# A change to a kernel

A Trainium2 kernel in raw Bass for eight cores. Each change is traced through the code before it is run; then its result is given, and at the end why.

## The inputs

From the reference program:

~~~python
D_MODEL = 1024
BATCH = 8
SEQ = 2048
DEPTH = 2
DEC_BATCH = 128
DEC_SEQ = 1
N_EVEN = (DEPTH + 1) // 2
N_ODD = DEPTH // 2
GLA_HEADS = 4
GLA_DK = D_MODEL // 2 // GLA_HEADS
GLA_DV = D_MODEL // GLA_HEADS
GLA_QK_WIDTH = GLA_HEADS * GLA_DK
GLA_V_WIDTH = GLA_HEADS * GLA_DV
GATE_RANK = 16
GATE_TEMP = 16.0
GLA_CHUNK = 64
SCONV_WIDTH = D_MODEL
SCONV_K = 3
CCONV_WIDTH = D_MODEL
CCONV_K = 31
RMS_EPS = 1e-6
LN_EPS = 1e-5
EVEN_SPLITS = (GLA_QK_WIDTH, GLA_QK_WIDTH, GLA_V_WIDTH, GLA_V_WIDTH, GATE_RANK,
               SCONV_WIDTH, SCONV_WIDTH, SCONV_WIDTH, SCONV_WIDTH)
EVEN_PROJ = sum(EVEN_SPLITS)
EVEN_MIX_WIDTH = GLA_V_WIDTH + SCONV_WIDTH
def setup_inputs(seed: int = 0) -> dict:
    key = jax.random.key(seed)
    ks = jax.random.split(key, 24)
    def nrm(k, shape, s):
        return jax.random.normal(k, shape, jnp.float32) * s
    return {
        'x_prompt': nrm(ks[0], (BATCH, SEQ, D_MODEL), 1.0),
        'x_sample': nrm(ks[1], (DEC_BATCH, DEC_SEQ, D_MODEL), 1.0),
        'state_gla': nrm(ks[2], (N_EVEN, DEC_BATCH, GLA_HEADS, GLA_DK, GLA_DV), 1.0),
        'state_sconv': nrm(ks[3], (N_EVEN, DEC_BATCH, SCONV_K - 1, SCONV_WIDTH), 1.0),
        'state_cconv': nrm(ks[4], (N_ODD, DEC_BATCH, CCONV_K - 1, CCONV_WIDTH), 0.5),
        'norm_g': 1.0 + nrm(ks[5], (DEPTH, D_MODEL), 0.02),
        'w_in_a': nrm(ks[6], (N_EVEN, D_MODEL, EVEN_PROJ), D_MODEL ** -0.5),
        'w_gate_up': nrm(ks[7], (N_EVEN, GATE_RANK, GLA_QK_WIDTH), GATE_RANK ** -0.5),
        'b_gate_up': nrm(ks[8], (N_EVEN, GLA_QK_WIDTH), 0.1),
        'gla_norm_g': 1.0 + nrm(ks[9], (N_EVEN, GLA_DV), 0.02),
        'w_sconv': nrm(ks[10], (N_EVEN, SCONV_K, SCONV_WIDTH), SCONV_K ** -0.5),
        'w_out_a': nrm(ks[11], (N_EVEN, EVEN_MIX_WIDTH, D_MODEL), EVEN_MIX_WIDTH ** -0.5),
        'w_in_c': nrm(ks[12], (N_ODD, D_MODEL, 3 * CCONV_WIDTH), D_MODEL ** -0.5),
        'b_in_c': nrm(ks[13], (N_ODD, 3 * CCONV_WIDTH), 0.02),
        'w_dwconv': nrm(ks[14], (N_ODD, CCONV_K, CCONV_WIDTH), CCONV_K ** -0.5),
        'b_dwconv': nrm(ks[15], (N_ODD, CCONV_WIDTH), 0.02),
        'ln_g': 1.0 + nrm(ks[16], (N_ODD, CCONV_WIDTH), 0.02),
        'ln_b': nrm(ks[17], (N_ODD, CCONV_WIDTH), 0.02),
        'w_out_c': nrm(ks[18], (N_ODD, CCONV_WIDTH, D_MODEL), CCONV_WIDTH ** -0.5),
        'b_out_c': nrm(ks[19], (N_ODD, D_MODEL), 0.02),
        'final_norm_g': 1.0 + nrm(ks[20], (D_MODEL,), 0.02),
    }
~~~

## The kernel

This version passes the check below. Parts that the changes do not touch are left out, as marked.

~~~python
import numpy as np
import ml_dtypes
from contextlib import ExitStack
import concourse.bass as bass
import concourse.mybir as mybir
from concourse.bass_utils import run_bass_kernel_spmd
F32 = mybir.dt.float32
BF16 = mybir.dt.bfloat16
AF = mybir.ActivationFunctionType
ALU = mybir.AluOpType
RMS_EPS = 1e-6
LN_EPS = 1e-5
NCORES = 8
NS = 16
TOK = 2048
# ... lines 16 to 35 left out
SMALLS = [("g0T", [128, 8]), ("g1T", [128, 8]), ("glaT", [128, 8]), ("wsT", [128, 8, 3]), ("wdT", [128, 8, 31]),
          ("bdw", [128, 8]), ("bdwg", [128, 32]), ("lng", [128, 8]), ("lnb", [128, 8]), ("binc", [128, 24])]
XTILES = [[0, 1, 2, 3], [4, 5, 6], [7, 8, 9], [10, 11, 12], [13, 14, 15, 16]]
class PsumUses:
    def __init__(self):
        self.count = [0] * 8
        self.of = {}
    def take(self, key, b):
        self.count[b] += 1
        self.of[key] = (b, self.count[b])
def build_nc():
    nc = bass.Bass("TRN2", target_bir_lowering=False)
    pe, dve, act, pool, sp = nc.tensor, nc.vector, nc.scalar, nc.gpsimd, nc.sync
    es = ExitStack()
    D = {}
    for name, shape, dt in IN_SPECS:
        D[name] = nc.dram_tensor(name, shape, dt, kind="ExternalInput").ap()
    for name, shape, dt in OUT_SPECS:
        D[name] = nc.dram_tensor(name, shape, dt, kind="ExternalOutput").ap()
    x1d = nc.dram_tensor("x1d", [TOK + NS, 1024], F32, kind="Internal").ap()
    ud = nc.dram_tensor("ud", [8, 128, 4, 512], BF16, kind="Internal").ap()
    yd = nc.dram_tensor("yd", [128, 8, 4, 512], F32, kind="Internal").ap()
    sems = {}
    def S(name):
        if name not in sems:
            sems[name] = es.enter_context(nc.semaphore(name))
        return sems[name]
    def sb(name, shape, dt, stack=None):
        return (stack or es).enter_context(nc.sbuf_tensor("sb_" + name, list(shape), dt))
# ... lines 65 to 76 left out
    Wab = [rr[:, c * 1024:(c + 1) * 1024].bitcast(BF16).rearrange("p (k g n) -> p k g n", k=8, g=2) for c in range(8)]
    Wz = rr[:, 8 * 1024:12 * 1024].bitcast(BF16).rearrange("p (c k n) -> p c k n", c=8, k=8)
    Woc = rr[:, 12 * 1024:16 * 1024].bitcast(BF16).rearrange("p (k n) -> p k n", k=8)
    fgbc = rr[:, 16 * 1024:17 * 1024]
    xo = [rr[:, i * 1024:(i + 1) * 1024] for i in range(8)]
# ... lines 82 to 90 left out
    sm = {nm: sb("c_" + nm, shp, F32) for nm, shp in SMALLS}
# ... lines 92 to 94 left out
    ssq2 = sb("ssq2", [128, 20], F32)
# ... lines 96 to 103 left out
    hT = sb("hT", [128, 8, TOK + NS], BF16)
# ... lines 105 to 160 left out
    qkp = xn1[:NS, :].bitcast(F32)
# ... lines 162 to 164 left out
    boutb = sb("boutb", [1, 1024], BF16, esC)
    row = sb("row", [128, 4, 128], F32, esC)
# ... lines 167 to 169 left out
    ysw = sb("ysw", [128, 8, 16], F32, esC)
    yss2 = sb("yss2", [128, 8, 2, 16], BF16, esC)
    ycTs = sb("ycTs", [128, 8, 16], BF16, esC)
    szs = sb("szs", [128, 8, 16], F32, esC)
# ... lines 174 to 177 left out
    scct = sb("scct", [128, 8, 16, 30], F32, esC1)
    ystage = [sb("ystage%d" % i, [128, 4, 512], F32, esC1) for i in range(2)]
# ... lines 180 to 182 left out
    X = [sb("X%d" % i, [128, 4, 520], BF16, esC1) for i in range(2)]
    uc = [sb("uc%d" % i, [128, 4, 512], BF16, esC1) for i in range(2)]
    sg = [sb("sg%d" % i, [128, 416], F32, esC1) for i in range(2)]
    esC1.close()
    esC2 = ExitStack()
    szc = [sb("szc%d" % i, [128, 512], F32, esC2) for i in range(8)]
    ycT = [sb("ycT%d" % i, [128, 8, 512], BF16, esC2) for i in range(2)]
# ... lines 190 to 200 stand in the diff
    n8 = [0]
    def r8(key):
        U.take(key, n8[0] % 8)
        n8[0] += 1
    def p1_steps():
        for b in range(5):
# ... lines 207 to 224 left out
    def r5(key):
        U.take(key, n5[0] % 5)
# ... lines 227 to 230 left out
    for t in range(16):
# ... lines 232 to 242 left out
        if t == 0:
            U.take("ob", 7)
# ... lines 245 to 251 left out
        U.take(("o0", t), 5)
        U.take(("o1", t), 6)
# ... lines 254 to 261 left out
        r5(("g0", t))
# ... lines 263 to 265 left out
        if t == 9:
            r5(("g0", 16))
            r5(("g1", 16))
# ... lines 269 to 274 left out
        r5(("g1", t))
# ... lines 276 to 281 left out
    for st in range(9):
        for b in range(5):
            if st == 0 and b == 0:
                U.take(("h1", 14), 4)
            if st == 0 and b == 2:
                U.take(("h1", 15), 5)
            if st < 8:
                U.take(("ca", st, b), 2 * ((5 * st + b) % 2))
                U.take(("cg", st, b), 2 * ((5 * st + b) % 2) + 1)
            if st > 0 and b < 4:
                U.take(("cy", 4 * st - 4 + b), 4 + b % 2)
    U.take("st0", 6)
    U.take("st1", 7)
    nz = [0]
# ... lines 296 to 324 stand in the diff
    full = [S("bank%d_full" % b) for b in range(8)]
    read = [S("bank%d_read" % b) for b in range(8)]
    def bk(key):
        return banks[U.of[key][0]]
    def bkb(key):
        return banks[U.of[key][0]][:].bitcast(BF16)
    def is_full(key):
        b, n = U.of[key]
        return full[b], n
    def is_read(key):
        b, n = U.of[key]
        return read[b], n
    def is_free(key):
        b, n = U.of[key]
        return read[b], n - 1
    def fills(key):
        return full[U.of[key][0]], 1
    def reads_out(key):
        return read[U.of[key][0]], 1
    def col0(t):
        return TOK if t == 16 else t * 128
    def nt(t):
        return NS if t == 16 else 128
# ... lines 348 to 351 left out
        sp.dma_start(out=xr[t % 3][:nt(t), :], in_=src).then_inc(S("x0_in%d" % (t % 3)), 16)
    def sp_x(t):
        if t >= 2:
            sp.wait_ge(S("x1_row%d" % (t % 2)), 32 * (t // 2))
            sp.wait_ge(S("dve_xn1"), t - 1)
        sp.dma_start(out=xt[t % 2][:], in_=D["x"][t * 128:(t + 1) * 128, :]).then_inc(S("x1_row%d" % (t % 2)), 16)
    def sp_A():
        for t in range(3):
            sp_x0(t)
        sp.dma_start(out=identb[:], in_=D["c_identb"]).then_inc(S("identb_in"), 16)
        for nm, _ in SMALLS:
            sp.dma_start(out=sm[nm][:], in_=D[nm]).then_inc(S("smalls_in"), 16)
        for t in range(3, 17):
            sp_x0(t)
        sp.dma_start(out=identf[:], in_=D["c_identf"]).then_inc(S("consts_in"), 16)
        sp.dma_start(out=trif[:], in_=D["c_trif"]).then_inc(S("consts_in"), 16)
        sp.dma_start(out=eye32[:], in_=D["c_eye32"]).then_inc(S("consts_in"), 16)
        sp.dma_start(out=phase[:], in_=D["c_phase"]).then_inc(S("consts_in"), 16)
        sp.dma_start(out=ssct[:], in_=D["ssct"]).then_inc(S("ssct_in"), 16)
        sp.dma_start(out=D["scs"][:, 0, :], in_=D["ssc"][:, 1, :]).then_inc(S("out_scs"), 16)
# ... lines 372 to 376 left out
        sp.dma_start(out=D["scs"][:, 1, :], in_=usT).then_inc(S("out_scs"), 16)
        sp.wait_ge(*is_read(("up", 0)))
        sp.dma_start(out=D["scp"].rearrange("j (c p) -> (j c) p", p=128), in_=ustT[:]).then_inc(S("out_scs"), 16)
        for t in range(16):
            for n in range(2):
                sp.wait_ge(*is_read(("out%d" % n, t)))
            sp.dma_start(out=x1d[t * 128:(t + 1) * 128, :], in_=xt[t % 2][:]).then_inc(S("x1_row%d" % (t % 2)), 16)
            if t < 14:
                sp_x(t + 2)
        sp.wait_ge(S("act_Sfin"), 4)
        sp.dma_start(out=D["glap"].rearrange("h d v -> d h v"), in_=Sfin).then_inc(S("out_glap"), 16)
    def rows(base, b, p):
        return base[512 * b:512 * (b + 1), :].rearrange("(i p) d -> p i d", p=4)[p]
    def sp_C():
# ... lines 391 to 456 stand in the diff
            sp.wait_ge(S("dve_dd"), 4 * (L - 3) + 4)
        sp.dma_start(out=ybl[L % 3][:].rearrange("k c (p n) -> k (c p) n", p=4),
                     in_=yd[:, 4 * h:4 * h + 4, :, 128 * b:128 * (b + 1)].rearrange("k c p n -> k (c p) n")).then_inc(S("yb_in%d" % (L % 3)), 16)
    def pool_wsc(c):
        if c >= 3:
            for nm in ("hb", "gc", "zb", "gb"):
# ... lines 463 to 468 left out
    def pool_A():
# ... lines 470 to 489 left out
            pool.dma_start(out=D["glas"][j // 2, 2 * (j % 2):2 * (j % 2) + 2].rearrange("h d v -> d h v"), in_=s0b[j % 4]).then_inc(S("s0_dma%d" % (j % 4)), 16)
            if j < 28:
                pool_s0(j + 4)
        pool.wait_ge(S("dve_oms"), 2)
        pool.dma_start(out=x1s, in_=D["xs"]).then_inc(S("xs_row"), 16)
# ... lines 495 to 529 stand in the diff
                pool.wait_ge(*is_read(("cz", b, c)))
                pool.tensor_tensor(out=ycT[b % 2][:, c, :], in0=sl[k % 2][:], in1=szc[c][:], op=ALU.mult).then_inc(S("pool_ycT"), 1)
        for i in range(4):
            pool.wait_ge(S("s0_dma%d" % i), 32 * 8)
    def pe_xT(t):
        n = nt(t)
        pe.wait_ge(S("dve_xn"), t + 1)
        pe.wait_ge(*is_free(("xT", t)))
        tv = bkb(("xT", t))
        for kc in range(8):
            mm = pe.transpose(tv[:, kc * n:(kc + 1) * n], xn0[t % 3][:n, kc * 128:(kc + 1) * 128], identb[:n, :n])
        mm.then_inc(*fills(("xT", t)))
    def pe_piece(c, b):
# ... lines 543 to 548 left out
        for nm, g in (("hb", 0), ("gc", 2), ("zb", 3), ("gb", 1)):
            key = ("P" + nm, c, b)
            pe.wait_ge(*is_free(key))
            for kc in range(8):
                mm = pe.matmul(bk(key)[:, :n], Wsc[c % 3][:, kc, g, :], hT[:, kc, 416 * b:416 * b + n], start=(kc == 0), stop=(kc == 7))
            mm.then_inc(*fills(key))
# ... lines 555 to 561 left out
    def pe_low(t):
# ... lines 563 to 566 left out
        pe.wait_ge(*is_free(("a", t)))
        for kc in range(8):
            mm = pe.matmul(bk(("a", t))[:16, :nt(t)], Wga[:, kc, :], hT[:, kc, col0(t):col0(t) + nt(t)], start=(kc == 0), stop=(kc == 7))
        mm.then_inc(*fills(("a", t)))
    def pe_la(t):
        pe.wait_ge(*is_read(("a", t)))
        pe.wait_ge(*is_free(("la", t)))
        pe.matmul(bk(("la", t))[:nt(t), :], aaug[0:17, :nt(t)], wgu[0:17, :], start=True, stop=True).then_inc(*fills(("la", t)))
    def pe_b(t):
        pe.wait_ge(*is_read(("la", t)))
        pe.wait_ge(*is_free(("b", t)))
        pe.matmul(bk(("b", t))[:], trib16[:], la[:], start=True, stop=True).then_inc(*fills(("b", t)))
        pe.wait_ge(*is_free(("bl", t)))
        for h in range(4):
            mm = pe.matmul(bk(("bl", t))[:, h:h + 1], la[:, h * 128:(h + 1) * 128], neg16[:, 0:1], start=True, stop=True)
        mm.then_inc(*fills(("bl", t)))
    def pe_proj(t, nm):
        if t in (0, 16):
            pe.wait_ge(S("w_in_" + nm[0]), 16)
        pe.wait_ge(*is_free((nm, t)))
        for kc in range(8):
            mm = pe.matmul(bk((nm, t))[:nt(t), :], hT[:, kc, col0(t):col0(t) + nt(t)], WG[nm][:, kc, :], start=(kc == 0), stop=(kc == 7))
        mm.then_inc(*fills((nm, t)))
# ... lines 590 to 639 left out
        for kc in range(8):
# ... lines 641 to 657 left out
        for kc in range(8):
# ... lines 659 to 669 left out
        for kc in range(8):
# ... lines 671 to 718 left out
        for half in range(2):
# ... lines 720 to 791 left out
    def pe_conv(g):
# ... lines 793 to 798 left out
        pe.wait_ge(*is_free(key))
        for m in range(9):
            mm = pe.matmul(bk(key)[:], Wcv[g % 8][:, m, :], X[c % 2][:, g % 4, 8 - m:520 - m], start=(m == 0), stop=(m == 8))
        mm.then_inc(*fills(key))
    def pe_stat(g):
        if g == 0:
            pe.wait_ge(*is_free("st0"))
            pe.wait_ge(*is_free("st1"))
        pe.wait_ge(S("dve_yst"), g + 1)
        pe.wait_ge(*is_read(("cy", g)))
        for i in range(2):
            mm = pe.matmul(bk("st%d" % i)[:], phase[:], yst[g % 2][:, i, :], start=(g == 0), stop=(g == 31))
            if g == 31:
                mm.then_inc(*fills("st%d" % i))
        if g < 31:
            mm.then_inc(S("pe_stat"), 1)
    def pe_z(b, c):
        key = ("cz", b, c)
        if b == 0 and c == 0:
            pe.wait_ge(S("wz_in"), 16 * 8)
        pe.wait_ge(*is_free(key))
        for kc in range(8):
            mm = pe.matmul(bk(key)[:], Wz[:, c, kc, :], hT[:, kc, 512 * b:512 * (b + 1)], start=(kc == 0), stop=(kc == 7))
        mm.then_inc(*fills(key))
    def pe_bc(b):
        if b == 0:
            pe.wait_ge(S("row_in"), 16)
            pe.wait_ge(S("act_rsl"), 1)
            pe.wait_ge(*is_free(("brs", 0)))
            pe.wait_ge(*is_free(("bnm", 0)))
        else:
            pe.wait_ge(S("dve_t2"), 8 * b)
        for key, src in ((("brs", b), rsl), (("bnm", b), nmr)):
            for p in range(4):
                mm = pe.matmul(bk(key)[:, 128 * p:128 * (p + 1)], row[:, p, :], src[:, 128 * b:128 * (b + 1)], start=True, stop=True)
            mm.then_inc(*fills(key))
    def pe_cout(key, lhs, n, ntok):
        pe.wait_ge(*is_free(key))
        pe.matmul(bk(key)[:ntok, :], onesb[0:1, :ntok], boutb[0:1, n * 512:(n + 1) * 512], start=True, stop=False)
        for c in range(8):
            mm = pe.matmul(bk(key)[:ntok, :], lhs[:, c, :], Woc[:, c, n * 512:(n + 1) * 512], start=False, stop=(c == 7))
        mm.then_inc(*fills(key))
    def pe_C():
        for c in range(9):
# ... lines 843 to 847 left out
            if c == 8:
                for i in range(4):
                    pe_z(0, i)
# ... lines 851 to 854 left out
                    pe_stat(g - 1)
        pe.wait_ge(S("dve_yss2"), 2)
        pe.wait_ge(*is_free("sts"))
        for c in range(8):
            mm = pe.matmul(bk("sts")[:, 0:32], onesdiv[:], yss2[:, c].rearrange("p a s -> p (a s)"), start=(c == 0), stop=(c == 7))
# ... lines 860 to 877 stand in the diff
                    pe.wait_ge(S("dve_ufs"), 8)
                    pe.wait_ge(S("dve_ufl"), 8)
                    pe.wait_ge(*is_free(("cT", i)))
# ... lines 881 to 898 stand in the diff
        if t >= 3:
            act.wait_ge(*is_full(("xT", t - 3)))
        act.activation(out=xn0[t % 3][:n, :], in_=xr[t % 3][:n, :], func=AF.Square, accum_out=ssq0[:n, t:t + 1]).then_inc(S("act_xsq"), 1)
        act.wait_ge(S("act_xsq"), t + 1)
        act.activation(out=rstd0[:n, t:t + 1], in_=ssq0[:n, t:t + 1], func=AF.Ln, scale=1.0 / 1024, bias=eps_r[:n, 0:1]).then_inc(S("act_xln"), 1)
        act.wait_ge(S("act_xln"), t + 1)
        act.activation(out=rstd0[:n, t:t + 1], in_=rstd0[:n, t:t + 1], func=AF.Exp, scale=-0.5).then_inc(S("act_xrs"), 1)
    def act_piece(c, b):
# ... lines 907 to 911 left out
        act.copy(out=hbs[k % 2][:, :n], in_=bk(("Phb", c, b))[:, :n]).then_inc(*reads_out(("Phb", c, b)))
        act.wait_ge(*is_full(("Pzb", c, b)))
        act.activation(out=szb[k % 2][:, :n], in_=bk(("Pzb", c, b))[:, :n], func=AF.Silu).then_inc(*reads_out(("Pzb", c, b)))
        act.wait_ge(*is_read(("Pgc", c, b)))
        act.activation(out=tb[k % 2][:, :n], in_=ub[k % 2][:, 2:2 + n], func=AF.Copy, scale=sm["wsT"][:, c, 2:3]).then_inc(S("act_t"), 1)
# ... lines 917 to 940 left out
    def act_v(t, n):
        key = ("v%d" % n, t)
        dst = vS if t == 16 else vbf[t % 2]
        act.wait_ge(*is_full(key))
        act.copy(out=dst[:nt(t), n * 512:(n + 1) * 512], in_=bk(key)[:nt(t), :]).then_inc(*reads_out(key))
# ... lines 946 to 972 left out
    def act_g(t, n):
# ... lines 974 to 978 left out
        dst = sgs[:, n * 512:(n + 1) * 512] if t == 16 else sgh[n][:]
# ... lines 980 to 984 left out
        act.copy(out=snr[:, j % 2, :], in_=s0r[:, j % 4, :]).then_inc(S("act_s0f"), 1)
    def act_x1(t):
        n = nt(t)
        src, jk = (x1s, oms) if t == 16 else (xt[t % 2], xn1)
        no = t if t < 12 else 12 if t == 16 else t + 1
        for half in range(2):
# ... lines 991 to 1000 left out
    def act_P2():
# ... lines 1002 to 1004 left out
        act.activation(out=aS, in_=bk(("la", 16))[:NS, :], func=AF.Exp, scale=-1.0 / 16).then_inc(*reads_out(("la", 16)))
# ... lines 1006 to 1010 left out
        act.copy(out=aT[:].rearrange("p h s -> p (h s)"), in_=bk(("pt", 16))[:, 0:64]).then_inc(*reads_out(("pt", 16)))
        act.wait_ge(*is_full(("pt2", 16)))
        act.copy(out=qT[:].rearrange("p h s -> p (h s)"), in_=bkb(("pt2", 16))[:, 0:64]).then_inc(*reads_out(("pt2", 16)))
# ... lines 1014 to 1017 left out
        for half in range(2):
            act.wait_ge(*is_full(("us", half)))
            act.copy(out=usT[:, half * 512:(half + 1) * 512], in_=bk(("us", half))[:16, :]).then_inc(*reads_out(("us", half)))
        act.wait_ge(*is_full(("up", 0)))
        act.copy(out=ustT[:], in_=bk(("up", 0))[:16, 0:128]).then_inc(*reads_out(("up", 0)))
# ... lines 1023 to 1053 left out
    def act_z(b, c):
        key = ("cz", b, c)
        act.wait_ge(*is_full(key))
        if b == 0 and c == 7:
            act.wait_ge(S("y_out0"), 64 * 4)
        if b > 0:
            act.wait_ge(S("pool_ycT"), 8 * b - 8 + c + 1)
        act.activation(out=szc[c][:].rearrange("k (p n) -> k p n", p=4), in_=bk(key)[:].rearrange("k (n p) -> k p n", p=4), func=AF.Silu,
                       bias=sm["binc"][:, 16 + c:17 + c]).then_inc(*reads_out(key))
    def act_sl(b, c):
        k = 8 * b + c
        act.wait_ge(S("dve_t2"), k + 1)
# ... lines 1066 to 1078 stand in the diff
        act.activation(out=rstd2[:n, q0:q1], in_=rstd2[:n, q0:q1], func=AF.Exp, scale=-0.5).then_inc(S("act_r2"), 1)
    def act_C():
        for c in range(9):
            for b in range(5):
                if c < 8:
                    k = 5 * c + b
                    n = 400 if b == 4 else 416
                    act.wait_ge(*is_full(("cg", c, b)))
                    if k >= 2:
                        act.wait_ge(*is_read(("ca", (k - 2) // 5, (k - 2) % 5)))
                    act.activation(out=sg[k % 2][:, :n], in_=bk(("cg", c, b))[:, :n], func=AF.Sigmoid, bias=sm["binc"][:, 8 + c:9 + c]).then_inc(*reads_out(("cg", c, b)))
            if c == 8:
                for i in range(4):
                    act_z(0, i)
            if c > 0:
                for b in range(4):
                    g = 4 * c - 4 + b
                    act.wait_ge(*is_full(("cy", g)))
                    if b == 0 and c >= 3:
                        act.wait_ge(S("y_out%d" % ((c - 1) % 2)), 64 * ((c - 1) // 2))
                    act.activation(out=ystage[(c - 1) % 2][:, b, :], in_=bk(("cy", g))[:], func=AF.Identity, bias=sm["bdwg"][:, g:g + 1]).then_inc(S("act_yc"), 1)
                    if g >= 2:
                        act.wait_ge(S("pe_stat"), g - 1)
                    act.activation(out=yst[g % 2][:, 1, :], in_=bk(("cy", g))[:], func=AF.Square, bias=sm["bdwg"][:, g:g + 1]).then_inc(*reads_out(("cy", g)))
        act.wait_ge(*is_full("sts"))
        act.activation(out=rsl[:, 512:528], in_=bk("sts")[:, 0:16], func=AF.Square).then_inc(S("act_msq"), 1)
        act.wait_ge(*is_full("st0"))
        act.activation(out=rsl[:, 0:512], in_=bk("st0")[:], func=AF.Square).then_inc(S("act_msq"), 1)
        act.wait_ge(S("dve_var"), 1)
        act.wait_ge(*is_read("st1"))
        act.activation(out=var[:], in_=var[:], func=AF.Ln, bias=eps_l[:, 0:1]).then_inc(S("act_vln"), 1)
        act.wait_ge(S("act_vln"), 1)
# ... lines 1111 to 1141 stand in the diff
        dve.tensor_scalar(out=xn0[t % 3][:n, :], in0=xr[t % 3][:n, :], scalar1=rstd0[:n, t:t + 1], scalar2=None, op0=ALU.mult).then_inc(S("dve_xn"), 1)
    def dve_hT(t):
        n = nt(t)
        dve.wait_ge(*is_full(("xT", t)))
        dve.tensor_tensor(out=hT[:, :, col0(t):col0(t) + n], in0=bkb(("xT", t))[:, 0:8 * n].rearrange("p (k t) -> p k t", k=8),
                          in1=sm["g0T"][:].rearrange("p (k o) -> p k o", o=1).broadcast_to([128, 8, n]), op=ALU.mult).then_inc(*reads_out(("xT", t)))
    def dve_piece(c, b):
# ... lines 1149 to 1156 left out
        dve.tensor_tensor(out=u[:, 2:2 + n], in0=bk(("Pgc", c, b))[:, :n], in1=hbs[k % 2][:, :n], op=ALU.mult).then_inc(*reads_out(("Pgc", c, b)))
# ... lines 1158 to 1168 left out
        dve.scalar_tensor_tensor(out=t[:, :m], in0=u[:, 1:1 + m], scalar=sm["wsT"][:, c, 1:2], in1=t[:, :m], op0=ALU.mult, op1=ALU.add).then_inc(S("dve_tap"), 1)
        dve.wait_ge(S("dve_tap"), 2 * k + 1)
        dve.scalar_tensor_tensor(out=t[:, :m], in0=u[:, 0:m], scalar=sm["wsT"][:, c, 0:1], in1=t[:, :m], op0=ALU.mult, op1=ALU.add).then_inc(S("dve_tap"), 1)
        if b == 4:
            for j in range(2):
                dve.wait_ge(S("dve_taps"), 2 * c + j)
                dve.scalar_tensor_tensor(out=t[:, 384:400], in0=ssct[:, c, j, :], scalar=sm["wsT"][:, c, j:j + 1], in1=t[:, 384:400], op0=ALU.mult, op1=ALU.add).then_inc(S("dve_taps"), 1)
        dve.wait_ge(*is_full(("Pgb", c, b)))
        dve.wait_ge(*is_read(("Pzb", c, b)))
        dve.tensor_tensor(out=z[:, :n], in0=bk(("Pgb", c, b))[:, :n], in1=z[:, :n], op=ALU.mult).then_inc(*reads_out(("Pgb", c, b)))
# ... lines 1179 to 1182 left out
        dve.tensor_tensor(out=yT[:, c, 416 * b:416 * b + n], in0=t[:, :n], in1=z[:, :n], op=ALU.mult).then_inc(S("dve_y"), 1)
# ... lines 1184 to 1243 left out
    def dve_om(t, n, no):
# ... lines 1245 to 1247 left out
        for hh in range(2):
            h = n * 2 + hh
            if t == 16:
                src, sc, gate, dst = osb[:, h * 256:(h + 1) * 256], rss, sgs[:, h * 256:(h + 1) * 256], oms
            else:
                src, sc, gate, dst = bk(("o%d" % n, t))[:, hh * 256:(hh + 1) * 256], rso, sgh[n][:, hh * 256:(hh + 1) * 256], om
            ins = dve.scalar_tensor_tensor(out=dst[:ntok, h * 256:(h + 1) * 256], in0=src, scalar=sc[:ntok, h:h + 1], in1=gate, op0=ALU.mult, op1=ALU.mult)
        ins.then_inc(*((S("dve_oms"), 1) if t == 16 else reads_out(("o%d" % n, t))))
    def dve_omT(t):
        n = nt(t)
        dst = omTs if t == 16 else omTf
        dve.wait_ge(*is_full(("omT", t)))
        dve.tensor_copy(out=dst[:, 0:8 * n], in_=bkb(("omT", t))[:, 0:8 * n]).then_inc(*reads_out(("omT", t)))
    def dve_out(t, n):
# ... lines 1262 to 1265 left out
        dst = (x1s if t == 16 else xt[t % 2])[:ntok, n * 512:(n + 1) * 512]
# ... lines 1267 to 1293 left out
    def dve_P2():
# ... lines 1295 to 1318 left out
        for t in range(16):
# ... lines 1320 to 1365 left out
            no = t if t < 10 else t + 1
# ... lines 1367 to 1379 left out
    def dve_u(c, b):
        k = 5 * c + b
        np_ = 384 if b == 4 else 416
# ... lines 1383 to 1398 left out
    def over_s(v):
        return v.rearrange("p (c o) -> p c o", o=1).broadcast_to([128, 8, 16])
# ... lines 1401 to 1409 left out
    def dve_sum_s():
# ... lines 1411 to 1418 left out
        dve.tensor_copy(out=yss2[:, :, 0, :], in_=yss[:]).then_inc(S("dve_yss2"), 1)
        dve.tensor_tensor(out=yss2[:, :, 1, :], in0=yss[:], in1=yss[:], op=ALU.mult).then_inc(S("dve_yss2"), 1)
    def dve_ln(b, c):
        k = 8 * b + c
        L = 2 * b + c // 4
        if c == 0:
            dve.wait_ge(*is_full(("brs", b)))
            dve.wait_ge(*is_full(("bnm", b)))
        if c % 4 == 0:
            dve.wait_ge(S("yb_in%d" % (L % 3)), 16 * (L // 3 + 1))
        dve.tensor_tensor(out=dd[k % 2][:], in0=ybl[L % 3][:, c % 4, :], in1=bk(("brs", b))[:], op=ALU.mult).then_inc(S("dve_dd"), 1)
        dve.wait_ge(S("dve_dd"), k + 1)
        if k >= 2:
            dve.wait_ge(S("act_sl"), k - 1)
        dve.tensor_tensor(out=t2[k % 2][:], in0=dd[k % 2][:], in1=bk(("bnm", b))[:], op=ALU.add).then_inc(S("dve_t2"), 1)
    def dve_ln_s():
        dve.tensor_tensor(out=ysw[:], in0=yss[:], in1=over_c(rsl[:, 512:528]), op=ALU.mult).then_inc(S("dve_ysw"), 1)
        dve.wait_ge(S("dve_ysw"), 2)
        dve.tensor_tensor(out=ysw[:], in0=ysw[:], in1=over_c(nmr[:, 512:528]), op=ALU.add).then_inc(S("dve_ysw"), 1)
        dve.wait_ge(S("dve_ysw"), 3)
        dve.tensor_tensor(out=ysw[:], in0=ysw[:], in1=over_s(sm["lng"][:]), op=ALU.mult).then_inc(S("dve_ysw"), 1)
        dve.wait_ge(S("dve_ysw"), 4)
        dve.tensor_tensor(out=ysw[:], in0=ysw[:], in1=over_s(sm["lnb"][:]), op=ALU.add).then_inc(S("dve_ysw"), 1)
    def dve_add(b, p, n):
        q = 4 * b + p
        key = ("cout", b, p, n)
        dve.wait_ge(*is_full(key))
        if n == 0:
            dve.wait_ge(S("xo_row%d" % (q % 8)), 32 * (q // 8) + 16)
        half = xo[q % 8][:, n * 512:(n + 1) * 512]
        dve.tensor_tensor(out=half, in0=bk(key)[:], in1=half, op=ALU.add).then_inc(*reads_out(key))
    def dve_fin(q, group):
        dve.wait_ge(S("act_r2"), group)
        t = xo[q % 8]
        dve.scalar_tensor_tensor(out=t, in0=t, scalar=rstd2[:, q:q + 1], in1=fgbc, op0=ALU.mult, op1=ALU.mult).then_inc(S("dve_fin"), 1)
    def dve_C():
        dve.wait_ge(*is_full(("out1", 15)))
        dve.wait_ge(S("xs_row"), 32)
        for i in range(2):
            dve.memset(X[i][:, :, 0:8], 0.0).then_inc(S("dve_pad"), 1)
# ... lines 1459 to 1474 left out
        dve.wait_ge(*is_full("sts"))
        dve.wait_ge(S("act_msq"), 1)
        dve.tensor_tensor(out=var[:, 512:528], in0=bk("sts")[:, 16:32], in1=rsl[:, 512:528], op=ALU.subtract).then_inc(S("dve_var"), 1)
        dve.wait_ge(*is_full("st1"))
        dve.wait_ge(S("act_msq"), 2)
        dve.tensor_tensor(out=var[:, 0:512], in0=bk("st1")[:], in1=rsl[:, 0:512], op=ALU.subtract).then_inc(*reads_out("st1"))
# ... lines 1481 to 1515 stand in the diff
    pool_C()
    pe_P1()
    pe_P2()
    pe_C()
    act_P1()
    act_P2()
# ... lines 1522 to 1527 left out
def _consts():
# ... lines 1529 to 1533 left out
    row = np.zeros((128, 4, 128), dtype=np.float32)
    for p in range(4):
        row[32 * p, p, :] = 1.0
    return {"c_row": row, "c_eye32": eye32, "c_phase": phase, "c_identb": identb, "c_identf": identf, "c_trif": trif}
# ... lines 1538 to 1551 left out
def make_in_maps(inp):
    f = lambda k: np.asarray(inp[k], dtype=np.float32)
    wa, wc = f("w_in_a")[0], f("w_in_c")[0]
    shared = {
# ... lines 1556 to 1558 left out
        "w_ab": _blocks(wc[:, 0:2048], 2), "w_z": _blocks(wc[:, 2048:3072], 1).reshape(8, 128, 8, 128), "w_oc": _km(f("w_out_c")[0]),
# ... lines 1560 to 1608 left out
~~~

## The check

Each version is built for the chip and then run in the instruction-level simulator with its race detector on. The run must end, and the outputs must be finite and agree with the reference within bounds. A version can fail by a data race, a semaphore race, a deadlock, NaN or inf, wrong values, a read of memory that it has not written, or a refusal by the build. The simulator fills memory that was never written with NaN and refuses most reads of bytes that still belong to an earlier tile.

## Change 1, to the kernel above

~~~diff
--- before.py
+++ after.py
@@ -190,11 +190,15 @@
     dd = [sb("dd%d" % i, [128, 512], F32, esC2) for i in range(2)]
     t2 = [sb("t2%d" % i, [128, 512], F32, esC2) for i in range(2)]
     sl = [sb("sl%d" % i, [128, 512], F32, esC2) for i in range(2)]
-    ybl = [sb("ybl%d" % i, [128, 4, 512], F32, esC2) for i in range(3)]
+    ybl2 = sb("ybl2", [128, 4, 512], F32, esC2)
     junk = sb("junk", [128, 1024], BF16, esC2)
+    sb("gap0", [128, 896], F32, esC2)
+    ybl1 = sb("ybl1", [128, 4, 512], F32, esC2)
+    sb("gap1", [128, 32], F32, esC2)
+    ybl = [sb("ybl0", [128, 4, 512], F32, esC2), ybl1, ybl2]
     xos = sb("xos", [16, 1024], F32, esC2)
-    usTc = ycT[1][:16, 0:4, :].rearrange("p c n -> p (c n)").bitcast(F32)
-    ccpb = ycT[1][:30, 4:8, :].rearrange("p c n -> p (c n)").bitcast(F32)
+    usTc = sb("usTc", [16, 1024], F32, esC2)
+    ccpb = sb("ccpb", [30, 1024], F32, esC2)
     esC2.close()
     esC.close()
     U = PsumUses()
@@ -296,29 +300,25 @@
     def rz(key):
         U.take(key, nz[0] % 3)
         nz[0] += 1
-    for c in range(4):
+    for c in range(8):
         rz(("cz", 0, c))
-    rz("sts")
     no = [0]
     def ro(key):
         U.take(key, 3 + no[0] % 3)
         no[0] += 1
-    for b in range(5):
-        if b < 4:
-            for c in range(4 if b == 0 else 0, 8):
-                rz(("cz", b, c))
-        if b == 0:
-            rz("czs")
-        if b < 4:
-            U.take(("brs", b), 6)
-            U.take(("bnm", b), 7)
-        if b == 1:
-            for i in range(4):
-                ro(("cT", i))
-        if b > 0:
-            for p in range(4):
-                for n in range(2):
-                    ro(("cout", b - 1, p, n))
+    ro("sts")
+    ro("czs")
+    for b in range(1, 4):
+        for c in range(8):
+            rz(("cz", b, c))
+    for i in range(4):
+        ro(("cT", i))
+    for b in range(4):
+        U.take(("brs", b), 6)
+        U.take(("bnm", b), 7)
+        for p in range(4):
+            for n in range(2):
+                ro(("cout", b, p, n))
         if b == 1:
             ro(("couts", 0))
             ro(("couts", 1))
@@ -391,66 +391,68 @@
         for n in range(2):
             sp.wait_ge(*is_read(("out%d" % n, 15)))
         sp.dma_start(out=wtap[:], in_=D["wtap"]).then_inc(S("wtap_in"), 16)
-        sp.dma_start(out=row[:], in_=D["c_row"]).then_inc(S("row_in"), 16)
-        sp.dma_start(out=scct[:], in_=D["scct"]).then_inc(S("scct_in"), 16)
-        sp.wait_ge(S("out_glap"), 16)
-        sp.dma_start(out=fgbc, in_=D["fgbc"]).then_inc(S("fg_in"), 16)
-        sp.dma_start(out=D["ccs"][:, 0:29, :], in_=D["scc"][:, 1:30, :]).then_inc(S("out_ccs"), 16)
-        for c in range(9):
-            if c < 8:
-                sp.wait_ge(*is_read(("ca", c, 4)))
-                sp.dma_start(out=ud[c], in_=uc[c % 2][:]).then_inc(S("u_out%d" % (c % 2)), 16)
-                sp.wait_ge(S("u_out%d" % (c % 2)), 16 * (c // 2 + 1))
-                if c >= 2:
-                    sp.wait_ge(*is_full(("cy", 4 * c - 5)))
-                for r in range(4):
-                    sp.dma_start(out=X[c % 2][32 * r:32 * r + 32, :, 8:520], in_=ud[c].rearrange("(g q) r n -> q r g n", g=4)[:, r]).then_inc(S("x_cv%d" % (c % 2)), 16)
+        for c in range(8):
+            sp.wait_ge(*is_read(("ca", c, 4)))
+            sp.dma_start(out=ud[c], in_=uc[c % 2][:]).then_inc(S("u_out%d" % (c % 2)), 16)
+            sp.wait_ge(S("u_out%d" % (c % 2)), 16 * (c // 2 + 1))
+            if c >= 2:
+                sp.wait_ge(*is_full(("cy", 4 * c - 5)))
+            for r in range(4):
+                sp.dma_start(out=X[c % 2][32 * r:32 * r + 32, :, 8:520], in_=ud[c].rearrange("(g q) r n -> q r g n", g=4)[:, r]).then_inc(S("x_cv%d" % (c % 2)), 16)
             if c > 0:
-                sp.wait_ge(*is_read(("cy", 4 * c - 1)))
-                for p in range(4):
-                    sp.dma_start(out=yd.rearrange("(g q) c p n -> q g c p n", g=4)[:, :, c - 1, p, :],
-                                 in_=ystage[(c - 1) % 2][32 * p:32 * p + 32, :, :]).then_inc(S("y_out%d" % ((c - 1) % 2)), 16)
-        sp.wait_ge(*is_full(("cg", 7, 4)))
+                sp_yd(c - 1)
+            if c == 0:
+                sp.dma_start(out=row[:], in_=D["c_row"]).then_inc(S("row_in"), 16)
+                for i in range(2):
+                    sp.wait_ge(S("x1_row%d" % i), 256)
+                sp.wait_ge(S("xs_row"), 32)
+            if c == 1:
+                sp.dma_start(out=scct[:], in_=D["scct"]).then_inc(S("scct_in"), 16)
+            if c == 3:
+                sp.wait_ge(S("out_glap"), 16)
+                sp.dma_start(out=fgbc, in_=D["fgbc"]).then_inc(S("fg_in"), 16)
+            if c == 5:
+                sp.dma_start(out=D["ccs"][:, 0:29, :], in_=D["scc"][:, 1:30, :]).then_inc(S("out_ccs"), 16)
+            sp.wait_ge(*is_full(("cg", c, 4)))
+            sp.dma_start(out=xo[c], in_=rows(x1d, c // 4, c % 4)).then_inc(S("xo_row%d" % c), 16)
         for i in range(2):
-            sp.wait_ge(S("x1_row%d" % i), 256)
-        sp.wait_ge(S("xs_row"), 32)
-        for q in range(8):
-            sp.dma_start(out=xo[q], in_=rows(x1d, q // 4, q % 4)).then_inc(S("xo_row%d" % q), 16)
+            sp.wait_ge(S("u_out%d" % i), 64)
+            sp.wait_ge(S("y_out%d" % i), 64 * 2)
+        sp_y(0)
+        sp.dma_start(out=xos[:], in_=x1d[TOK:TOK + NS, :]).then_inc(S("xos_in"), 16)
+        sp_yd(7)
         for i in range(2):
             sp.wait_ge(S("y_out%d" % i), 64 * 4)
-        sp.wait_ge(S("dve_yss2"), 2)
-        sp_y(0)
-        sp.wait_ge(*is_read("st0"))
-        sp_y(1)
-        sp_y(2)
-        sp.dma_start(out=xos[:], in_=x1d[TOK:TOK + NS, :]).then_inc(S("xos_in"), 16)
-        sp_y(3)
-        sp_y(4)
+        for L in range(1, 5):
+            sp_y(L)
         for i in range(4):
             sp.wait_ge(*is_read(("cT", i)))
-        sp.dma_start(out=D["ccs"][:, 29, :], in_=usTc).then_inc(S("out_ccs"), 16)
-        sp.dma_start(out=D["ccp"], in_=ccpb).then_inc(S("out_ccs"), 16)
-        for L in range(5, 7):
+        sp.dma_start(out=D["ccs"][:, 29, :], in_=usTc[:]).then_inc(S("out_ccs"), 16)
+        sp.dma_start(out=D["ccp"], in_=ccpb[:]).then_inc(S("out_ccs"), 16)
+        for L in range(5, 8):
             sp_y(L)
         for b in range(4):
-            if b == 1:
-                sp_y(7)
             for p in range(4):
                 q = 4 * b + p
                 sp.wait_ge(S("dve_fin"), q + 1)
                 sp.dma_start(out=rows(D["y"], b, p), in_=xo[q % 8]).then_inc(S("xo_row%d" % (q % 8)), 16)
-            if b == 0:
-                sp.wait_ge(S("dve_fins"), 1)
-                sp.dma_start(out=D["ys"], in_=xos[:]).then_inc(S("out_ys"), 16)
             if b < 2:
                 for p in range(4):
                     q = 4 * b + p
                     sp.wait_ge(S("xo_row%d" % q), 32)
                     sp.dma_start(out=xo[q], in_=rows(x1d, b + 2, p)).then_inc(S("xo_row%d" % q), 16)
+            if b == 2:
+                sp.wait_ge(S("dve_fins"), 1)
+                sp.dma_start(out=D["ys"], in_=xos[:]).then_inc(S("out_ys"), 16)
         sp.wait_ge(S("out_ccs"), 48)
         sp.wait_ge(S("out_ys"), 16)
         for q in range(8):
             sp.wait_ge(S("xo_row%d" % q), 64)
+    def sp_yd(c):
+        sp.wait_ge(*is_read(("cy", 4 * c + 3)))
+        for p in range(4):
+            sp.dma_start(out=yd.rearrange("(g q) c p n -> q g c p n", g=4)[:, :, c, p, :],
+                         in_=ystage[c % 2][32 * p:32 * p + 32, :, :]).then_inc(S("y_out%d" % (c % 2)), 16)
     def sp_y(L):
         b, h = divmod(L, 2)
         if L >= 3:
@@ -495,35 +497,44 @@
         for n in range(2):
             pool.wait_ge(*is_read(("out%d" % n, 16)))
         pool.dma_start(out=x1d[TOK:TOK + NS, :], in_=x1s).then_inc(S("xs_row"), 16)
-        for c in range(8):
-            if c == 0:
-                pool.wait_ge(*is_full(("q", 15)))
-                pool.wait_ge(*is_full(("k", 15)))
-            if c == 4:
+        pool.wait_ge(*is_full(("q", 15)))
+        pool.wait_ge(*is_full(("k", 15)))
+        for c in range(4):
+            pool.dma_start(out=Wab[c], in_=D["w_ab"][c]).then_inc(S("wab_in%d" % c), 16)
+    def pool_w(c):
+        if c in (2, 3):
+            if c == 2:
                 pool.wait_ge(*is_full(("v0", 15)))
                 pool.wait_ge(*is_full(("v1", 15)))
-            pool.dma_start(out=Wab[c], in_=D["w_ab"][c]).then_inc(S("wab_in%d" % c), 16)
-        pool.wait_ge(*is_full(("g0", 15)))
-        pool.wait_ge(*is_full(("g1", 15)))
-        for c in range(8):
-            pool.dma_start(out=Wz[:, c], in_=D["w_z"][c]).then_inc(S("wz_in"), 16)
-        for n in range(2):
-            pool.wait_ge(*is_full(("out%d" % n, 15)))
-        pool.dma_start(out=boutb[:], in_=D["bout"]).then_inc(S("bout_in"), 16)
-        pool.dma_start(out=Woc, in_=D["w_oc"]).then_inc(S("woc_in"), 16)
+            for i in range(2 * c, 2 * c + 2):
+                pool.dma_start(out=Wab[i], in_=D["w_ab"][i]).then_inc(S("wab_in%d" % i), 16)
+        if c in (4, 5):
+            if c == 4:
+                pool.wait_ge(*is_full(("g0", 15)))
+                pool.wait_ge(*is_full(("g1", 15)))
+            for i in range(4 * c - 16, 4 * c - 12):
+                pool.dma_start(out=Wz[:, i], in_=D["w_z"][i]).then_inc(S("wz_in"), 16)
+        if c == 6:
+            for n in range(2):
+                pool.wait_ge(*is_full(("out%d" % n, 15)))
+            pool.dma_start(out=boutb[:], in_=D["bout"]).then_inc(S("bout_in"), 16)
+            pool.dma_start(out=Woc, in_=D["w_oc"]).then_inc(S("woc_in"), 16)
     def pool_C():
         pool.wait_ge(S("wtap_in"), 16)
         for g in range(32):
             if g >= 8:
                 pool.wait_ge(*is_full(("cy", g - 8)))
+                if g % 4 == 0:
+                    pool_w(g // 4)
             pool.tensor_tensor(out=Wcv[g % 8][:].rearrange("k m (p c) -> k (m p) c", p=4),
                                in0=eye32[:].rearrange("k (o c) -> k o c", o=1).broadcast_to([128, 36, 32]),
                                in1=wtap[:, g, :].rearrange("k (j o) -> k j o", o=1).broadcast_to([128, 36, 32]), op=ALU.mult).then_inc(S("pool_wcv"), 1)
         for b in range(4):
             for c in range(8):
                 k = 8 * b + c
-                if c == 0 and b == 1:
-                    pool.wait_ge(S("out_ccs"), 48)
+                if c == 0 and b == 0:
+                    for i in range(2):
+                        pool.wait_ge(S("y_out%d" % i), 64 * 4)
                 if c == 0 and b >= 2:
                     pool.wait_ge(*is_full(("cout", b - 2, 3, 1)))
                 pool.wait_ge(S("act_sl"), k + 1)
@@ -860,18 +871,18 @@
         mm.then_inc(*fills("sts"))
         pe_z(0, 4)
         pe_stat(31)
-        for b in range(5):
-            if b < 4:
-                for c in range(5 if b == 0 else 0, 8):
-                    pe_z(b, c)
-            if b == 0:
-                pe.wait_ge(*is_free("czs"))
-                for c in range(8):
-                    for kc in range(8):
-                        mm = pe.matmul(bk("czs")[:, 16 * c:16 * c + 16], Wz[:, c, kc, :], hT[:, kc, TOK:TOK + NS], start=(kc == 0), stop=(kc == 7))
-                mm.then_inc(*fills("czs"))
-            if b < 4:
-                pe_bc(b)
+        pe_z(0, 5)
+        pe_z(0, 6)
+        pe.wait_ge(*is_free("czs"))
+        for c in range(8):
+            for kc in range(8):
+                mm = pe.matmul(bk("czs")[:, 16 * c:16 * c + 16], Wz[:, c, kc, :], hT[:, kc, TOK:TOK + NS], start=(kc == 0), stop=(kc == 7))
+        mm.then_inc(*fills("czs"))
+        pe_bc(0)
+        pe_z(0, 7)
+        for b in range(1, 4):
+            for c in range(8):
+                pe_z(b, c)
             if b == 1:
                 for i in range(4):
                     src, np_ = (ufs, 16) if i < 2 else (ufl, 30)
@@ -881,18 +892,22 @@
                     for cc in range(4):
                         mm = pe.transpose(bk(("cT", i))[:np_, cc * 128:(cc + 1) * 128], src[:, (i % 2) * 4 + cc, :], identf[:])
                     mm.then_inc(*fills(("cT", i)))
-            if b > 0:
-                pe.wait_ge(S("pool_ycT"), 8 * b)
-                if b == 1:
-                    pe.wait_ge(S("woc_in"), 16)
-                    pe.wait_ge(S("bout_in"), 16)
-                for p in range(4):
-                    for n in range(2):
-                        pe_cout(("cout", b - 1, p, n), ycT[(b - 1) % 2][:, :, 128 * p:128 * (p + 1)], n, 128)
-            if b == 1:
+                pe_bc(1)
+                pe.wait_ge(S("woc_in"), 16)
+                pe.wait_ge(S("bout_in"), 16)
+            pe_outs(b - 1)
+            if b < 3:
+                pe_bc(b + 1)
+            if b == 2:
                 pe.wait_ge(S("dve_ycTs"), 1)
                 for n in range(2):
                     pe_cout(("couts", n), ycTs, n, NS)
+        pe_outs(3)
+    def pe_outs(b):
+        pe.wait_ge(S("pool_ycT"), 8 * b + 8)
+        for p in range(4):
+            for n in range(2):
+                pe_cout(("cout", b, p, n), ycT[b % 2][:, :, 128 * p:128 * (p + 1)], n, 128)
     def act_x(t):
         n = nt(t)
         act.wait_ge(S("x0_in%d" % (t % 3)), 16 * (t // 3 + 1))
@@ -1066,13 +1081,14 @@
         if k >= 2:
             act.wait_ge(S("pool_ycT"), k - 1)
         act.activation(out=sl[k % 2][:], in_=t2[k % 2][:], func=AF.Silu, scale=sm["lng"][:, c:c + 1], bias=sm["lnb"][:, c:c + 1]).then_inc(S("act_sl"), 1)
-    def act_fin(no, q0, q1):
-        for q in range(q0, q1):
-            n = NS if q == 16 else 128
-            for half in range(2):
-                act.wait_ge(*is_read(("couts", half) if q == 16 else ("cout", q // 4, q % 4, half)))
-            act.wait_ge(S("act_ssq2"), fin_no(q))
-            act.activation(out=junk[:n, :], in_=xos[:] if q == 16 else xo[q % 8], func=AF.Square, accum_out=ssq2[:n, q:q + 1]).then_inc(S("act_ssq2"), 1)
+    def act_sq(q):
+        n = NS if q == 16 else 128
+        for half in range(2):
+            act.wait_ge(*is_read(("couts", half) if q == 16 else ("cout", q // 4, q % 4, half)))
+        act.wait_ge(S("act_ssq2"), fin_no(q))
+        act.activation(out=junk[:n, :], in_=xos[:] if q == 16 else xo[q % 8], func=AF.Square, accum_out=ssq2[:n, q:q + 1]).then_inc(S("act_ssq2"), 1)
+    def act_rs(no, q0, q1):
+        n = NS if q0 == 16 else 128
         act.wait_ge(S("act_ssq2"), fin_no(q1 - 1) + 1)
         act.activation(out=rstd2[:n, q0:q1], in_=ssq2[:n, q0:q1], func=AF.Ln, scale=1.0 / 1024, bias=eps_r[:n, 0:1]).then_inc(S("act_r2ln"), 1)
         act.wait_ge(S("act_r2ln"), no + 1)
@@ -1111,31 +1127,44 @@
         act.activation(out=rsl[:], in_=var[:], func=AF.Exp, scale=-0.5).then_inc(S("act_rsl"), 1)
         for c in range(4, 8):
             act_z(0, c)
-        for b in range(4):
-            for c in range(8):
-                act_sl(b, c)
-            if b == 0:
-                act.wait_ge(*is_read("czs"))
-                act.activation(out=szs[:], in_=szs[:], func=AF.Silu).then_inc(S("act_szs"), 1)
-                act.wait_ge(S("dve_ysw"), 5)
-                act.activation(out=ysw[:], in_=ysw[:], func=AF.Silu).then_inc(S("act_ysw"), 1)
-            if b < 3:
-                for c in range(8):
-                    act_z(b + 1, c)
-            if b == 0:
-                for i in range(4):
-                    act.wait_ge(*is_full(("cT", i)))
-                    np_, dst = (16, usTc) if i < 2 else (30, ccpb)
-                    act.copy(out=dst[:, (i % 2) * 512:(i % 2 + 1) * 512], in_=bk(("cT", i))[:np_, :]).then_inc(*reads_out(("cT", i)))
-            if b == 1:
-                act_fin(0, 0, 4)
-                act_fin(1, 16, 17)
-            elif b > 1:
-                act_fin(b, 4 * b - 4, 4 * b)
-        act_fin(4, 12, 14)
-        act_fin(5, 14, 16)
+        for c in range(8):
+            act_sl(0, c)
+            if c > 0:
+                act_z(1, c - 1)
+        act_z(1, 7)
+        for i in range(4):
+            act.wait_ge(*is_full(("cT", i)))
+            np_, dst = (16, usTc) if i < 2 else (30, ccpb)
+            act.copy(out=dst[:np_, (i % 2) * 512:(i % 2 + 1) * 512], in_=bk(("cT", i))[:np_, :]).then_inc(*reads_out(("cT", i)))
+        for c in range(8):
+            act_sl(1, c)
+            if c in (3, 5, 7):
+                act_sq((c - 3) // 2)
+        act_sq(3)
+        act_rs(0, 0, 4)
+        for c in range(8):
+            act_z(2, c)
+            act_sl(2, c)
+        act.wait_ge(*is_read("czs"))
+        act.activation(out=szs[:], in_=szs[:], func=AF.Silu).then_inc(S("act_szs"), 1)
+        act.wait_ge(S("dve_ysw"), 5)
+        act.activation(out=ysw[:], in_=ysw[:], func=AF.Silu).then_inc(S("act_ysw"), 1)
+        for q in range(4, 8):
+            act_sq(q)
+        act_rs(1, 4, 8)
+        for c in range(8):
+            act_z(3, c)
+            act_sl(3, c)
+        for q in range(8, 12):
+            act_sq(q)
+        act_sq(16)
+        act_rs(2, 8, 12)
+        act_rs(3, 16, 17)
+        for q in range(12, 16):
+            act_sq(q)
+            act_rs(q - 8, q, q + 1)
     def fin_no(q):
-        return 4 if q == 16 else q if q < 4 else q + 1
+        return 12 if q == 16 else q if q < 12 else q + 1
     def dve_x(t):
         n = nt(t)
         dve.wait_ge(S("act_xrs"), t + 1)
@@ -1481,35 +1510,48 @@
         dve.wait_ge(S("act_rsl"), 1)
         dve.scalar_tensor_tensor(out=nmr[:, 512:528], in0=bk("sts")[:, 0:16], scalar=-1.0, in1=rsl[:, 512:528], op0=ALU.mult, op1=ALU.mult).then_inc(*reads_out("sts"))
         dve.scalar_tensor_tensor(out=nmr[:, 0:512], in0=bk("st0")[:], scalar=-1.0, in1=rsl[:, 0:512], op0=ALU.mult, op1=ALU.mult).then_inc(*reads_out("st0"))
-        for b in range(5):
-            for c in range(8):
-                if b < 4:
-                    dve_ln(b, c)
-                if b == 0 and c == 3:
-                    dve.wait_ge(*is_full("czs"))
-                    dve.tensor_tensor(out=szs[:], in0=bk("czs")[:, 0:128].rearrange("p (c s) -> p c s", c=8),
-                                      in1=over_s(sm["binc"][:, 16:24]), op=ALU.add).then_inc(*reads_out("czs"))
-                if b > 0:
-                    dve_add(b - 1, c // 2, c % 2)
-                if b > 1 and c > 3:
-                    dve_fin(4 * b - 12 + c, (1, 3, 4)[b - 2])
-            if b == 0:
-                dve_ln_s()
-                dve.wait_ge(S("act_szs"), 1)
-                dve.wait_ge(S("act_ysw"), 1)
-                dve.tensor_tensor(out=ycTs[:], in0=ysw[:], in1=szs[:], op=ALU.mult).then_inc(S("dve_ycTs"), 1)
-            if b == 1:
-                dve.wait_ge(S("xos_in"), 16)
-                for n in range(2):
-                    dve.wait_ge(*is_full(("couts", n)))
-                    half = xos[:, n * 512:(n + 1) * 512]
-                    dve.tensor_tensor(out=half, in0=bk(("couts", n))[:NS, :], in1=half, op=ALU.add).then_inc(*reads_out(("couts", n)))
-                dve.wait_ge(S("fg_in"), 16)
-            if b == 2:
-                dve.wait_ge(S("act_r2"), 2)
+        for c in range(8):
+            dve_ln(0, c)
+        dve.wait_ge(*is_full("czs"))
+        dve.tensor_tensor(out=szs[:], in0=bk("czs")[:, 0:128].rearrange("p (c s) -> p c s", c=8),
+                          in1=over_s(sm["binc"][:, 16:24]), op=ALU.add).then_inc(*reads_out("czs"))
+        for c in range(10):
+            if c < 8:
+                dve_ln(1, c)
+            if c >= 2:
+                dve_add(0, (c - 2) // 2, c % 2)
+        dve.wait_ge(S("fg_in"), 16)
+        for c in range(8):
+            dve_ln(2, c)
+        dve_ln_s()
+        dve.wait_ge(S("act_szs"), 1)
+        dve.wait_ge(S("act_ysw"), 1)
+        dve.tensor_tensor(out=ycTs[:], in0=ysw[:], in1=szs[:], op=ALU.mult).then_inc(S("dve_ycTs"), 1)
+        for q in range(4):
+            dve_add(1, q, 0)
+            dve_add(1, q, 1)
+            dve_fin(q, 1)
+        dve.wait_ge(S("xos_in"), 16)
+        for n in range(2):
+            dve.wait_ge(*is_full(("couts", n)))
+            half = xos[:, n * 512:(n + 1) * 512]
+            dve.tensor_tensor(out=half, in0=bk(("couts", n))[:NS, :], in1=half, op=ALU.add).then_inc(*reads_out(("couts", n)))
+        for c in range(8):
+            dve_ln(3, c)
+        for q in range(4):
+            dve_add(2, q, 0)
+            dve_add(2, q, 1)
+            dve_fin(4 + q, 2)
+        for q in range(4):
+            dve_add(3, q, 0)
+            dve_add(3, q, 1)
+            if q == 0:
+                dve.wait_ge(S("act_r2"), 4)
                 dve.scalar_tensor_tensor(out=xos[:], in0=xos[:], scalar=rstd2[:NS, 16:17], in1=fgbc[:NS, :], op0=ALU.mult, op1=ALU.mult).then_inc(S("dve_fins"), 1)
-        for q in range(12, 16):
-            dve_fin(q, 5 if q < 14 else 6)
+            dve_fin(8 + q, 3)
+            if q > 0:
+                dve_fin(11 + q, 4 + q)
+        dve_fin(15, 8)
     sp_A()
     sp_C()
     pool_A()
~~~

### Trace

1. Hunks, in order.
 - SBUF: `ybl` becomes three scattered tiles with `gap0`/`gap1`; `usTc` and `ccpb` get their own bytes instead of `ycT[1]`.
 - PSUM plan: all `cz` on banks 0-2; `sts`, `czs`, `cT`, `cout`, `couts` rotate over 3-5; `brs`/`bnm` on 6/7.
 - SP: `row`, `scct`, `fgbc`, `ccs` and `xo[c]` loads move into the c loop; `sp_yd` is split out; `sp_y(0)` is early; final stores are reordered.
 - Pool: weight loads become `pool_w`; a `y_out` wait replaces the `out_ccs` wait.
 - PE: tail reordered, with `pe_outs`.
 - ACT: `act_fin` splits into `act_sq` and `act_rs`; new interleaving and a new `fin_no`.
 - DVE: tail unrolled, with a new order of `dve_add` and `dve_fin`.

2. SBUF. `szc` 16384, `ycT` 16384, and `dd`, `t2`, `sl` 12288 put `ybl2` at 45056-53248 from the start of `esC2`. Then come `junk` to 55296, `gap0` to 58880, `ybl1` to 67072, `gap1` to 67200 and `ybl0` to 75392. The base and the tiles on lines 180-182 are left out. `X` takes 8320 bytes, which equals `ybl1` plus `gap1`, and `uc` takes 8192, which equals `ybl0`, so the layout looks made to lay them over each other. The total against the limit cannot be formed.

3. Are the early `sp_y(0)` and `xos` loads safe on that layout? SP has already waited `u_out` to 64 and `is_read(("ca", 7, 4))`, which covers `uc` and `sg`. `sp_y(0)` also needs `yd` chunks 0-3, through `y_out` at 128. Could later chunks meet that wait? ACT writes chunk 4's `ystage` only after `y_out0` reaches 128, and chunk 5's only after `y_out1` reaches 128. `sp_yd(4)` and `sp_yd(5)` follow those through `is_read(cy)`. The first 128 are therefore fixed.

4. `xo[c]` overlays `Wab[c]`. It waits `is_full(("cg", c, 4))`, after the last matmul on that weight block. At c = 0 SP waits `x1_row` at 256 each and `xs_row` at 32, so `x1d` is complete. The DVE lines that use `scct` are left out, so its later load cannot be judged against them.

5. Bank order. In the 3-5 rotation, `sts` is index 0, `czs` 1, `cT` 2-5, `cout(0)` 6-13, `cout(1)` 14-21, `couts` 22-23, and `cout(2)` starts at 24. PE issues `sts`, `czs`, `cT`, `pe_outs(0)`, `pe_outs(1)`, `couts`, `pe_outs(2)`, `pe_outs(3)`: the same order. For `cz`, PE issues (0,0..7) and then blocks 1 to 3, also matching. `pe_bc(b)` for b > 0 waits `dve_t2` at 8b, after DVE's last read of banks 6 and 7.

6. Deadlock? First trip: `cz(0,6)` on bank 0 needs `cz(0,3)` read, which ACT does at c == 8. `cz(0,7)` on bank 1 needs `cz(0,4)`, which ACT reads after `act_rsl` and which does not need `pe_bc(0)`. Middle: `act_sq(0)` follows `act_sl(1,3)` and needs `dve_add(0,0,1)`. DVE issues that after `dve_ln(1,3)`, whose wait is `act_sl` at 10, already met. `pe_bc(2)` needs `dve_t2` at 16, which DVE reaches while `pe_outs(0)` drains. Last: `pe_bc(3)` precedes `couts`, and `dve_ln(3,...)` follows the `couts` adds. No cycle appears in the printed lines.

7. ACT counters. `fin_no` gives q for 0-11, 12 for q = 16, and q + 1 for 12-15. The squares run 0..11, 16, 12..15, which agrees. `act_rs` numbers 0..7 raise `act_r2` to 1..8. DVE asks 1 for rows 0-3, 2 for 4-7, 3 for 8-11, 4 for the sample row, and 5 to 8 for 12-15. These agree.

8. `dve_fin` is one counter, and each call does `.then_inc(S("dve_fin"), 1)`. SP uses it by row number: `sp.wait_ge(S("dve_fin"), q + 1)` before storing `xo[q % 8]`. Does DVE finish rows in numeric order? `dve_fin(q, 1)` gives rows 0-3 (counts 1-4) and `dve_fin(4 + q, 2)` gives rows 4-7 (counts 5-8). In the last loop:
 - q = 0: `dve_fin(8, 3)`, count 9; the second call is excluded by `if q > 0`.
 - q = 1: `dve_fin(9, 3)`, count 10, then `dve_fin(12, 5)`, count 11.
 - q = 2: `dve_fin(10, 3)`, count 12, then row 13, count 13.
 - q = 3: row 11, count 14, then row 14, count 15.
 - After the loop: row 15, count 16.

9. SP at b = 2. Row 8 waits for 9 and row 9 for 10: correct. Row 10 waits for 11, which row 12 supplies. Row 10's in-place `scalar_tensor_tensor` on `xo[2]` raises the count only to 12, and DVE issues `dve_add(3, 2, 0)` and `dve_add(3, 2, 1)` before it. Row 11 waits for 12, which row 10 supplies, while row 11 itself makes 14.

10. Does another wait order the store of row 10 after `dve_fin(10, 3)`? Between SP's stores of rows 9 and 10 stands only that `dve_fin` wait. The `dve_fins` wait comes after all four stores, and DVE raises it before row 8's finish. `xo_row2` orders the reload only. In reverse, `dve_fin(10, 3)` waits only `act_r2` at 3, so nothing makes it wait for the store. The DMA read of `xo[2]` and DVE's write of the same bytes are unordered, and likewise `xo[3]`.

11. At b = 3, rows 12-15 wait for 13-16 and were finished at 11, 13, 15 and 16, so those stores are covered. The fault is confined to rows 10 and 11. Rows 0-7 are in order, so the `xo` reloads are safe.

12. Remaining places: Pool waits both `y_out` at 256 before writing `ycT`, and waits `cout(b-2,3,1)` before reuse; `pool_w` reuses the earlier weight regions after PE fill waits. No certain fault there.

13. Weighing: the interleaved finish of row 12 breaks a counter that SP reads as a row index. The missing order holds on every schedule, whatever the timing. Unscaled rows would also give wrong values, but the race detector should report the unordered `xo[2]` accesses first. The forecast is a data race between SP's output DMA and the final DVE scaling.

Verdict before the run: it fails with a data race (chance of passing: 3 in 100).

### Result

The version failed with a data race.

~~~text
RaceCondition: Single-core race (core 0)
WRITE(sb_rr) without proper synchronization with prior op READ(sb_rr) that updates xo_row2 to 64, but this WRITE only waited on xo_row2 >= 48. The prior op is SDMA packets on HWDGE queue of SP (qSPDynamicHW) engines 0,1,2,3,4,5,6,7,8,9,10,11,12,13,14,15 (#183 on engine 0).
Prior Instruction I-383 :  SP DMACopy out=[dt.float32@y_set+1050624:[[4096, 128], [1, 1024]]] in=[dt.float32@sb_rr_set+2048:[[17408, 128], [1, 1024]]] queue=qSPDynamicHW mode=Copy oob_is_err=True cce_op=AluOpType.bypass single_packet=False ant_dge_precooked=True  update:S[xo_row2]+=16
Current Instruction I-11712 : DVE TensorScalarPtr out=[dt.float32@sb_rr_set+2048:[[17408, 128], [1, 1024]]] in=[dt.float32@sb_rr_set+2048:[[17408, 128], [1, 1024]], dt.float32@sb_rstd2_set+10:[[20, 128], [1, 1]], dt.float32@sb_rr_set+16384:[[17408, 128], [1, 1024]]] op0=AluOpType.mult reverse0=False op1=AluOpType.mult reverse1=False apply_transpose=False is_tensor_scalar_addr=False is_scalar_tensor_tensor=True is_tensor_tensor_scan=False negate_second_output=False  update:S[dve_fin]++1
~~~

## Trying a fix

Steps 8 to 10 found this. The READ taking xo_row2 to 64 is SP's store of row 10; the DVE WRITE, which waited only for 48, is dve_fin(10, 3). Store waits must be 12 for row 10 and 14 for row 11; DVE keeps its interleaving.

~~~diff
--- before.py
+++ after.py
@@ -435,5 +435,5 @@
             for p in range(4):
                 q = 4 * b + p
-                sp.wait_ge(S("dve_fin"), q + 1)
+                sp.wait_ge(S("dve_fin"), {10: 12, 11: 14}.get(q, q + 1))
                 sp.dma_start(out=rows(D["y"], b, p), in_=xo[q % 8]).then_inc(S("xo_row%d" % (q % 8)), 16)
             if b < 2:
~~~

Rows 10 and 11 raise dve_fin to 12 and 14, so their stores now follow their scaling; rows 12 to 15 wait for 13 to 16, at or above their own counts. No deadlock arises: DVE needs only reloads that SP issued before its b = 2 stores. The reported write came near DVE's end, so little stays hidden; wrong values or a fault in left-out lines remain the risk. Chance of passing: 90 in 100.

The patched version passed the check.

The pass confirms that the store waits of 12 and 14 remove the reported race and that no second fault stops the simulator; the patched version was not run on a chip. The patch cures the fault and keeps DVE's interleaving, with no surplus wait on rows 10 and 11. SP stores in row order, so row 12, finished at 11, still stands behind row 11's wait for 14. The check asked for no other change.

## Why change 1 failed

The rule comes from the code: on a counter that one engine raises in its own order, a wait for a count orders, of that counter's increments, only those that reach it. It covers row q only if row q's increment is among them. Before the change `dve_C` finished rows 0 to 15 in numeric order, so SP's `q + 1` was the right count for every row. A chip could be harmed too (not run): the code lets the store send unscaled or half-scaled rows.

The trace in hindsight. Steps 8 to 10 decided it. Step 2's total and step 4's `scct` reads rested on left-out lines. The patched version's pass shows that the SBUF layout, bank order and ACT counters of steps 2 to 7 raise nothing in the simulator. The `xo[3]` case follows from the same count, but no message names it, and no run tested its wait of 14 alone.

To carry over. When a change reorders or interleaves steps that share one counter, list the new order of increments beside each consumer's expected index. Check that count q + 1 still means item q is done, or give the consumer a count by which it is.
